# A change to a kernel

A Trainium2 kernel in raw Bass. Each change is traced through the code before it is run; then its result is given, and at the end why.

## The inputs

From the reference program:

~~~python
D_MODEL = 2048
BATCH = 1
SEQ = 256
DEPTH = 1
MIX_WIDTH = D_MODEL
ATTN_WIDTH = MIX_WIDTH // 2
REC_WIDTH = MIX_WIDTH - ATTN_WIDTH
N_ATTN_HEADS = 8
V_HEAD_DIM = ATTN_WIDTH // N_ATTN_HEADS
QK_NOPE_DIM = 128
QK_ROPE_DIM = 64
QK_HEAD_DIM = QK_NOPE_DIM + QK_ROPE_DIM
Q_LORA_RANK = 512
KV_LORA_RANK = 256
ROPE_THETA = 10000.0
Q_BLOCK = 128
N_REC_HEADS = 8
REC_HEAD_DIM = REC_WIDTH // N_REC_HEADS
CONV_WIDTH = 4
LRU_C = 8.0
N_PEER_HEADS = 8
PEER_TOPK = 16
N_KEYS = 128
N_EXPERTS = N_KEYS * N_KEYS
PEER_QUERY_DIM = 256
PEER_HALF = PEER_QUERY_DIM // 2
TOKEN_CHUNK = 128
EPS = 1e-6
OFF_CQ = 0
OFF_CKV = OFF_CQ + Q_LORA_RANK
OFF_KR = OFF_CKV + KV_LORA_RANK
OFF_XR = OFF_KR + QK_ROPE_DIM
OFF_YG = OFF_XR + REC_WIDTH
IN_COLS = OFF_YG + REC_WIDTH
DEPTH_2 = 2
GRID_W = 64
CTX_LEN = 256
D_MLSTM = D_MODEL // 2
N_MLSTM_HEADS = 4
MLSTM_HEAD_DIM = D_MLSTM // N_MLSTM_HEADS
MLSTM_CHUNK = 64
QK_CONV = 3
N_DIR = 2
D_POOL = D_MODEL - D_MLSTM
D_SGU = D_MODEL
def setup_inputs(seed=0):
    out = dict(first_inputs(seed))
    for name, value in second_inputs(seed + 1).items():
        if name != "x":
            out[name + "_2"] = value
    return out
def setup_inputs(seed=0):
    import zlib
    import numpy as np
    out = dict(_drawn_inputs(seed))
    spreads = {}
    factors = {'b_rgate': 4.877,
     'b_igate': 2.826,
     'ffn_norm_g': 7.313,
     'ctx_2': 8.0,
     'c_ctx_2': 6.251,
     'ada_b_2': 5.298,
     'conv_qk_2': 54.424,
     'b_igate_2': 64.0,
     'b_fgate_2': 3.56,
     'mh_norm_g_2': 8.0,
     'pool_scale_2': 8.0,
     'sgu_ln_g_2': 8.0,
     'sgu_ln_b_2': 45.24,
     'b_sp_2': 7.182}
    for name, (base, spread) in spreads.items():
        noise = np.random.default_rng([zlib.crc32(name.encode()), seed]).standard_normal(out[name].shape)
        drawn = base * np.exp(spread * noise) if base else spread * noise
        out[name] = __import__('jax').numpy.asarray(drawn.astype(out[name].dtype))
    for name, factor in factors.items():
        out[name] = (out[name] * factor).astype(out[name].dtype)
    return out
~~~

## The kernel

This version passes the check below. Parts that the changes do not touch are left out, as marked.

~~~python
from contextlib import ExitStack
import numpy as np
import concourse.bass as bass
from concourse import mybir
F32 = mybir.dt.float32
F32R = mybir.dt.float32r
I32 = mybir.dt.int32
U32 = mybir.dt.uint32
ALU = mybir.AluOpType
ACT = mybir.ActivationFunctionType
AX = mybir.AxisListType
P = 128
D = 2048
S = 256
TT = S // P
KD = D // P
EPS, LN_EPS = 1e-6, 1e-5
# ... lines 18 to 20 left out
QL, KVL = 512, 256
# ... lines 22 to 24 left out
GRID_W = 64
# ... lines 26 to 39 left out
ROW_AT = {row: n for n, row in enumerate(ROW_LIST)}
# ... lines 41 to 50 left out
ADA_PLACE = [("early", "xn0", "xn1", "x0", "x1")[_n % 5] for _n in range(16)]
ADA_PLACE += [("early", "xn0", "xn1")[_n % 3] for _n in range(8)]
ADA_PLACE += [("early", "xc", "xn0", "xn1")[_n % 4] for _n in range(21)]
# ... lines 54 to 62 stand in the diff
    ADA_AT["odd", _c] = (0, 1, 0, 1)
NO_ADA = (0, 0, 0, 0)
def ada_dots_until(n):
    return sum(2 if dual else 1 for _, _, dual in ADA_SEQ[:n])
LAT = (("l_q", 0), ("l_q", 1), ("l_k", 0), ("l_k", 1), ("l_g", 0), ("l_v", 0), ("l_v", 1), ("l_u", 0), ("l_u", 1),
       ("l_o", 0), ("l_o", 1), ("l_zp", 0), ("l_zp", 1), ("l_z", 0), ("l_z", 1))
LAT_HEAD = {("l_u", 1): 0, ("l_o", 0): 1, ("l_o", 1): 2, ("l_zp", 0): 3}
LO_POOL = ("l_u", "l_o", "l_zp", "l_z")
LO_BOTH = ()
def lo_engine(name, c, j):
    if name in LO_POOL:
        return "pool"
    first = (name, c) in (("l_q", 0), ("w_even", 0), ("odd", 0))
# ... lines 76 to 78 left out
for _name, _n in (("mix_g", 16), ("q_g", 4), ("kv_g", 2), ("attn_g", 8), ("rec_g", 8), ("conv_w", 32),
# ... lines 80 to 92 left out
class Plan:
    def __init__(self):
        self.unit, self.slot, self.release, self.loads = {}, {}, [], []
# ... lines 96 to 99 left out
    def units(self, name, n):
        for i in range(n):
            self.unit[name, i] = len(self.unit)
    def gemm(self, name, chunks, slots, units, width):
        for c in range(chunks):
            self.gemm_chunk(name, c, slots, units, width)
    def gemm_chunk(self, name, c, slots, units, width):
        for i in range(units):
            self.unit[name, c * units + i] = len(self.unit)
        for s in range(slots):
            self.slot[name, c, s] = len(self.loads)
            self.loads.append((name, c, s, width))
            if s < slots - 1:
# ... lines 113 to 119 stand in the diff
    def ada_slots(self, count):
        for _ in range(count):
            n = self.ada
            self.ada += 1
            self.slot["ada", n] = len(self.loads)
            self.loads.append(("ada", n, 0, 2048))
            self.release.append((("ada_dot", ada_dots_until(n + 1)),))
    def split_chunk(self, name, c, units):
        for i in range(units):
            self.unit[name, c * units + i] = len(self.unit)
        for j in range(8):
            eng = lo_engine(name, c, j)
            self.piece[name, c, j] = len(self.piece)
            self.lo[eng] += 1
            self.piece_lo.append((eng, self.lo[eng]))
            if j % 2:
                self.slot[name, c, j // 2] = len(self.loads)
                self.loads.append((name, c, j // 2, 2048))
                self.release.append(tuple(("lo_" + e, count) for e, count in self.piece_lo[-2:]))
                self.ada_slots(ADA_AT.get((name, c), NO_ADA)[j // 2])
            if j < 7:
                self.piece_used += 1
                self.piece_release.append(("piece", self.piece_used))
            else:
                self.piece_release.append(("unit", self.unit[name, (c + 1) * units - 1]))
    def split_gemm(self, name, chunks, units):
        for c in range(chunks):
            self.split_chunk(name, c, units)
    def mlstm(self, h):
        for name in ("mb", "ms"):
            for i in (2 * h, 2 * h + 1):
                self.unit[name, i] = len(self.unit)
def make_plan():
    p = Plan()
    p.units("xT", 8)
    p.gemm("in_q", 1, 4, 2, 2048)
    p.gemm("in_kv", 1, 4, 2, 4 * 320)
    p.gemm("in_x", 2, 4, 2, 2048)
    p.units("cqT", 2)
    p.units("ckvT", 1)
    p.gemm("uq", 3, 1, 2, 2048)
    p.gemm("ukv", 4, 1, 2, 1024)
    p.units("gates", 8)
    p.gemm("in_y", 2, 4, 2, 2048)
    p.units("qkT", 16)
    for step in range(2 * NH + 2):
        for name, lag in (("score", 0), ("probT", 1), ("pv", 2)):
            if 0 <= step - lag < 2 * NH:
                p.unit[name, step - lag] = len(p.unit)
        if step == REC_STEP:
            p.units("rec_ss", 1)
    for c in range(4):
# ... lines 172 to 174 left out
        else:
            for i in (2 * c - 2, 2 * c - 1):
                p.unit["fT", i] = len(p.unit)
    for h in range(PH):
        p.gemm(("pq", h), 1, 2, 1, 2048)
        if h == 0:
            for i in (6, 7):
                p.unit["fT", i] = len(p.unit)
# ... lines 183 to 191 stand in the diff
        name, c = step
        if name == "l_g":
            p.gemm("l_g", 1, 1, 1, 256)
        else:
            p.split_chunk(name, c, 2)
# ... lines 197 to 199 left out
        if step in LAT_HEAD:
            h = LAT_HEAD[step]
            for i in range(4):
                p.unit["mn", 4 * h + i] = len(p.unit)
            if h + 1 < MH:
                p.mlstm(h + 1)
        if step == ("l_zp", 1):
            p.units("rT", 4)
            p.units("yp", 4)
        if step == ("l_z", 0):
            for i in range(4):
                p.unit["yT", i] = len(p.unit)
    p.units("gb0", 4)
    p.split_chunk("w_even", 0, 2)
    for i in range(4, 8):
        p.unit["yT", i] = len(p.unit)
    for c in range(1, 4):
        p.split_chunk("w_even", c, 2)
    p.units("x3T", 8)
    for c in range(10):
        p.split_chunk("odd", c, 2)
    p.units("sp", 8)
    p.split_chunk("odd", 10, 2)
    p.units("y3T", 4)
    p.units("gb1", 4)
    p.split_chunk("odd", 11, 2)
# ... lines 226 to 234 left out
def build(nc, t, out):
    plan = make_plan()
    ctx = ExitStack()
    with ctx:
# ... lines 239 to 241 left out
        def sem(name):
            if name not in sems:
                sems[name] = ctx.enter_context(nc.semaphore(name))
            return sems[name]
# ... lines 246 to 249 left out
        HT = sb("HT", KD * S)
        XN = sb("XN", TT * D)
# ... lines 252 to 257 left out
        HI = over("hi", 4096)
        LO_EVEN = over("lo_even", 12288)
        HI_Y = over("hi_y", 12288 + 16392)
        LO_Y = over("lo_y", 12288 + 10248)
# ... lines 262 to 275 left out
        def column(name, i=0):
            at = COLS[name][0] + i
            return col[:, at:at + 1]
# ... lines 279 to 283 left out
        def st(at, n=1):
            return stat[:, at:at + n]
# ... lines 286 to 292 left out
        ht = HT[:, :].rearrange("p (k s) -> p k s", k=KD)
# ... lines 294 to 304 left out
        CQ = w(12312, 1024).rearrange("p (t n) -> p t n", t=TT)
        CKR = w(13336, 640).rearrange("p (t n) -> p t n", t=TT)
        CQT = w(13976, 1024).rearrange("p (k s) -> p k s", k=4)
        CKVT = w(15000, 512).rearrange("p (k s) -> p k s", k=2)
# ... lines 309 to 370 left out
        KC2 = w(16392, 2048).rearrange("p (j s) -> p j s", j=8)
# ... lines 372 to 379 left out
        ZP = w(12296, 2048).rearrange("p (t n) -> p t n", t=TT)
        OG = w(14344, 2048).rearrange("p (t n) -> p t n", t=TT)
        ZT = [w(14344 + 1024 * c, 1024).rearrange("p (t n) -> p t n", t=TT) for c in range(2)]
        UP = XN[:, 0:2048].rearrange("p (t n) -> p t n", t=TT)
        HM = XN[:, 2048:4096].rearrange("p (t n) -> p t n", t=TT)
# ... lines 385 to 388 left out
        WHOLE_Y = w(4096, 2048).rearrange("p (b n) -> p b n", b=4)
# ... lines 390 to 392 left out
        WHOLE = w(8192, 2048).rearrange("p (b n) -> p b n", b=4)
# ... lines 394 to 411 left out
        def ada_place(n):
# ... lines 413 to 416 left out
            full = {"xc": "x0", "cond": "x1"}.get(name, name)
            return PLACES[name], sem("ada_" + full), 16 * sum(name_ in (name, full) for name_ in ADA_PLACE[:n + 1])
        def bank(key):
            b = plan.unit[key] % BANKS
            return psum[:, 512 * b:512 * b + 512]
        def wait_unit(eng, key):
            u = plan.unit[key]
            eng.wait_ge(sem(f"bank_full{u % BANKS}"), u // BANKS + 1)
        def give(ins, key):
            u = plan.unit[key]
            ins.then_inc(sem(f"bank_free{u % BANKS}"), 1)
        def gave(eng, key):
            u = plan.unit[key]
            eng.wait_ge(sem(f"bank_free{u % BANKS}"), u // BANKS + 1)
        def chain(eng, name):
            count = [0]
            def seq(ins):
                count[0] += 1
                ins.then_inc(sem(name), 1)
                eng.wait_ge(sem(name), count[0])
# ... lines 437 to 464 left out
        def _(pool):
            nc.gpsimd.memset(XR[:, :, 0:3], 0.0).then_inc(sem("padded"), 1)
            def ada_loads(first, last):
                for n in range(first, last):
# ... lines 469 to 479 left out
                    place, full, _ = ada_place(n)
                    pool.dma_start(place, t["ada"][l, k]).then_inc(full, 16)
# ... lines 482 to 492 left out
            for n, (table, tt, j) in enumerate(ROW_LIST):
# ... lines 494 to 505 left out
                row, full, _ = row_place(n)
# ... lines 507 to 510 left out
                ).then_inc(full, 16)
            def whole_lo(name, hi, lo, whole, units):
                for i in units:
                    n = i // 2
                    pool.wait_ge(turned(name, "act"), turned_before[name] + n + 1)
                    nc.gpsimd.tensor_tensor(lo[:, 2 * i:2 * i + 2, :],
                                            whole[:, n % 2, :].rearrange("p (a s) -> p a s", a=2),
                                            hi[:, 2 * i:2 * i + 2, :], ALU.subtract).then_inc(turned(name, "pool"), 1)
# ... lines 519 to 536 left out
        def _(pe):
# ... lines 538 to 542 left out
            def close(ins, key):
                ins.then_inc(sem(f"bank_full{plan.unit[key] % BANKS}"), 1)
# ... lines 545 to 564 left out
            def token_gemm(name, chunks, lhs, slots=4, kps=4, width=512):
                for c in range(chunks):
                    token_chunk(name, c, lhs, slots, kps, width)
            def feature_chunk(name, c, rhs, before={}):
                o = [open_unit((name, 2 * c + i)) for i in range(2)]
                for s in range(4):
                    if s in before:
                        before[s]()
                    sl = slot_of(name, c, s)
                    for kk in range(4):
                        k = 4 * s + kk
                        for m4 in range(4):
                            a, b = m4 // 2, m4 % 2
                            m = nc.tensor.matmul(o[a][:, S * b:S * b + S], sl[:, kk * 512 + m4 * P:kk * 512 + m4 * P + P],
                                                 rhs[:, k, :], start=(k == 0 and b == 0), stop=(k == KD - 1 and b == 1))
                            if k == KD - 1 and b == 1:
                                close(m, (name, 2 * c + a))
                    if s < 3:
                        m.then_inc(sem("slot_used"), 1)
            def feature_gemm(name, chunks, rhs):
                for c in range(chunks):
                    feature_chunk(name, c, rhs)
# ... lines 587 to 592 left out
            def split_chunk(name, c, hi, lo, features, fresh=None, between={}):
# ... lines 594 to 622 left out
            def gate_gemm(name, rhs):
                sl = slot_of(name, 0, 0)
                o = open_unit((name, 0))
                for g in range(2):
                    for k in range(KD):
                        m = nc.tensor.matmul(o[0:8, g * S:g * S + S], sl[:, k * 16 + 8 * g:k * 16 + 8 * g + 8],
                                             rhs[:, k, :], start=(k == 0), stop=(k == KD - 1))
                close(m, (name, 0))
            def split_gates(name, lo):
                pe.wait_ge(sem("gate_w_lo"), 1)
                o = open_unit((name, 0))
                for g in range(2):
                    for k in range(KD):
                        a = k * 16 + 8 * g
                        for b, (wt, x_) in enumerate(((GATE_W[:, a:a + 8], HI), (GATE_W[:, a:a + 8], lo),
                                                      (GATE_W[:, 256 + a:264 + a], HI))):
                            m = nc.tensor.matmul(o[0:8, g * S:g * S + S], wt, x_[:, k, :],
                                                 start=(k == 0 and b == 0), stop=(k == KD - 1 and b == 2))
                close(m, (name, 0))
            def transposes(name, tiles, src, first=0):
                for i in range(first, tiles // 2):
                    o = open_unit((name, i))
                    for kk in range(2):
                        for tt in range(TT):
                            m = nc.tensor.transpose(o[:, kk * S + tt * P:kk * S + (tt + 1) * P],
                                                    src(2 * i + kk, tt), IDENT)
                    close(m, (name, i))
# ... lines 650 to 654 left out
            for tt in range(TT):
                pe.wait_ge(sem("scaled_ready"), tt + 1)
                for i in range(8):
# ... lines 658 to 661 left out
                                             SCALED[tt], start=True, stop=True)
                    if tt == TT - 1:
# ... lines 664 to 673 stand in the diff
            pe.wait_ge(sem("wg_loaded"), 16)
            pe.wait_ge(sem("xc_ready"), 8)
# ... lines 676 to 680 left out
            feature_gemm("in_y", 2, ht)
# ... lines 682 to 728 left out
            token_chunk("w_out", 0, MIX, before={1: att_turn, 2: lambda: pe.wait_ge(sem("mix_att"), 4)})
            def f_turn(c):
                def turn():
                    pe.wait_ge(sem("x1_ready"), 2 * c + 2)
                    for i in (2 * c, 2 * c + 1):
                        o = open_unit(("fT", i))
                        for kk in range(2):
                            for tt in range(TT):
                                k = 2 * i + kk
                                m = nc.tensor.transpose(o[:, kk * S + tt * P:kk * S + (tt + 1) * P],
                                                        x3[:, tt, k * P:(k + 1) * P], IDENT)
                        close(m, ("fT", i))
# ... lines 741 to 743 left out
            def head_part(h, o, b, sl, ks):
                for k in ks:
                    m = nc.tensor.matmul(o[:, S * b:S * b + S], sl[:, k * P:(k + 1) * P], ht[:, k, :],
                                         start=(k == 0 and b == 0), stop=(k == KD - 1 and b == 1))
# ... lines 748 to 758 left out
            for h in range(PH):
                o = open_unit((("pq", h), 0))
                sl = [slot_of(("pq", h), 0, 0)]
                if h == 0:
# ... lines 763 to 766 left out
                    sl.append(slot_of(("pq", h), 0, 1))
# ... lines 768 to 771 left out
                else:
# ... lines 773 to 775 left out
                    sl.append(slot_of(("pq", h), 0, 1))
                    m = head_part(h, o, 1, sl[1], range(0, 16))
# ... lines 778 to 786 stand in the diff
                pe.wait_ge(sem("diag_ready"), j + 1)
                pe.wait_ge(full, value)
# ... lines 789 to 804 left out
            def latent_chunk(name, c):
                if name == "l_g":
                    split_gates("l_g", LO_EVEN)
                else:
                    split_chunk(name, c, HI, LO_EVEN, name in ("l_q", "l_k"), fresh="x2T" if (name, c) == LAT[0] else None)
            def m_scores(h):
# ... lines 811 to 816 left out
                for i, kk in enumerate((KC2, KL2)):
# ... lines 818 to 844 left out
            y_src = lambda k, tt: UP[:, tt, k * P:(k + 1) * P] if k < 8 else HM[:, tt, (k - 8) * P:(k - 7) * P]
# ... lines 846 to 857 left out
            pe.wait_ge(sem("convs_done"), 3)
# ... lines 859 to 866 left out
            latent_chunk("l_zp", 1)
# ... lines 868 to 887 left out
                close(m, ("yp", i))
            latent_chunk("l_z", 0)
# ... lines 890 to 901 stand in the diff
                if i % 4 == 0:
                    pe.wait_ge(sem("xhat_ready"), TT * (i // 4 + 1))
# ... lines 904 to 910 left out
            split_chunk("odd", 0, HI, LO_ODD, False, fresh="x3T")
            for c in range(1, 10):
                split_chunk("odd", c, HI, LO_ODD, False)
# ... lines 914 to 923 left out
            def y3_turn(c):
                def turn():
                    pe.wait_ge(sem("y3_ready"), c + 1)
                    transposes("y3T", 4 * c + 4, lambda k, tt: U3[:, tt, k * P:(k + 1) * P], first=2 * c)
                return turn
            split_chunk("odd", 10, HI, LO_ODD, False)
# ... lines 930 to 933 left out
            split_chunk("odd", 11, HI, LO_ODD, False, between={5: y3_turn(2)})
            split_chunk("w_odd", 0, HI_3, LO_3, False, fresh="y3T", between={3: y3_turn(3)})
# ... lines 936 to 938 left out
        def _(act):
# ... lines 940 to 958 left out
            def split_T(name, scale=None, bias=None, hi=HI, whole=WHOLE, units=range(0, 8, 2)):
                for i in units:
                    n = i // 2
                    wait_unit(act, (name, i))
                    if n >= 2:
                        act.wait_ge(turned(name, "pool"), turned_before[name] + n - 1)
                    src, tmp = bank((name, i)), whole[:, n % 2, :]
                    for kk in range(2):
                        k = 2 * i + kk
                        kw = {}
                        if scale is not None:
                            kw["scale"] = scale(k)
                        if bias is not None:
                            kw["bias"] = bias(k)
                        m = A(tmp[:, kk * S:kk * S + S], src[:, kk * S:kk * S + S], ACT.Identity, **kw)
                        if kk == 0:
                            seq(m)
                    give(m, (name, i))
                    gave(act, (name, i))
                    A(hi[:, 2 * i:2 * i + 2, :], tmp.rearrange("p (a s) -> p a s", a=2), ACT.Copy)\
                        .then_inc(turned(name, "act"), 1)
            def split_hi(name, c, first=0, last=8):
                for j in range(first, last):
                    n = plan.piece[name, c, j]
                    slot = plan.slot[name, c, j // 2]
                    if j % 2 == 0:
                        act.wait_ge(sem(f"slot_full{slot % RING}"), 16 * (slot // RING + 1))
                    if n >= PIECES:
                        kind, value = plan.piece_release[n - PIECES]
                        if kind == "piece":
                            act.wait_ge(sem("piece_used"), value)
                        else:
                            act.wait_ge(sem(f"bank_full{value % BANKS}"), value // BANKS + 1)
                    at = 2048 * (slot % RING) + 1024 * (j % 2)
                    A(split[:, 2048 * (n % PIECES):2048 * (n % PIECES) + 1024], ring[:, at:at + 1024], ACT.Copy)\
                        .then_inc(sem("hi_ready"), 1)
# ... lines 995 to 1007 left out
            for n in range(2):
                A(COND1[n], COND1[n], ACT.Silu).then_inc(sem("cond_ready"), 1)
# ... lines 1010 to 1110 left out
            for i in range(8):
# ... lines 1112 to 1115 left out
                if tt == 1 and c:
                    evac_T("fT", ht, scale=lambda k: column("ffn_g", k), units=(2 * c - 2,))
            evac_T("fT", ht, scale=lambda k: column("ffn_g", k), units=(6,))
            def scores_evac(h):
# ... lines 1120 to 1127 left out
                act.sem_inc(sem(f"bank_free{plan.unit[key] % BANKS}"), 1)
# ... lines 1129 to 1138 left out
            wait_unit(act, (("pq", PH - 1), 0))
            act.dma_start(HT[:, :], t["ctxT"]).then_inc(sem("ctx_loaded"), 16)
# ... lines 1141 to 1147 stand in the diff
                m = A(ht[:, k, :], ht[:, k, :], ACT.Identity, scale=ada_v[:, 0, 16 + k, 1:2], bias=ada_v[:, 0, k, 1:2])
                m.then_inc(sem("ctx_ready"), 1)
            def gate_evac(name, at):
                wait_unit(act, (name, 0))
                o = bank((name, 0))
                seq(A(LIF[0:8, 0, at:at + S], o[0:8, 0:S], ACT.Identity, bias=column("b_i")[0:8, :]))
# ... lines 1154 to 1160 stand in the diff
                    wait_unit(act, (name, i))
# ... lines 1162 to 1173 stand in the diff
                if j == 64:
                    gate_exp(1)
                if j >= DIAGS:
                    act.wait_ge(sem("row_added"), j - DIAGS + 1)
                A(DIAG[j % DIAGS], IDENT, ACT.Copy, scale=PACT[:, j:j + 1]).then_inc(sem("diag_ready"), 1)
# ... lines 1179 to 1184 stand in the diff
            act.dma_start(POOLC, t["pool_c"]).then_inc(sem("poolc_loaded"), 16)
            for i in range(4):
                split_T("x2T", scale=lambda k: ada_v[:, 0, 16 + k, 0:1], bias=lambda k: ada_v[:, 0, k, 0:1],
                        units=(2 * i,))
                split_hi("l_q", 0, i, i + 1)
            split_hi("l_q", 0, 4, 8)
# ... lines 1191 to 1210 left out
            def value_chunk(c):
                for i in (2 * c, 2 * c + 1):
                    wait_unit(act, ("l_v", i))
                    m = A(VL[:, i % 2, 2 * c:2 * c + 2, 0:MD], bank(("l_v", i)).rearrange("p (a s) -> p a s", a=2),
                          ACT.Copy)
                    give(m, ("l_v", i))
                    gave(act, ("l_v", i))
# ... lines 1218 to 1234 left out
            def conv_silu(dst, count):
                act.wait_ge(sem("conv_ready"), count)
                A(dst, dst, ACT.Silu).then_inc(sem("convs_done"), 1)
# ... lines 1238 to 1241 left out
            def z_chunk(c):
                for i in (2 * c, 2 * c + 1):
                    wait_unit(act, ("l_z", i))
                    if i == 0:
                        act.wait_ge(sem("og_used"), 1)
# ... lines 1247 to 1250 left out
            def latent_hi(name, c, evac=None):
                if name == "l_g":
                    slot = plan.slot["l_g", 0, 0]
                    act.wait_ge(sem(f"slot_full{slot % RING}"), 16 * (slot // RING + 1))
                    A(GATE_W[:, 0:256], ring[:, 2048 * (slot % RING):2048 * (slot % RING) + 256], ACT.Copy)\
                        .then_inc(sem("gate_w_hi"), 1)
                else:
                    split_hi(name, c, 0, 4)
                if evac is not None:
                    evac(LAT[LAT.index((name, c)) - 1][1])
                if name != "l_g":
                    split_hi(name, c, 4, 8)
            l_u = lat_evac(UP, "l_u", ACT.Copy, "up_ready")
            l_o = lat_evac(OG, "l_o", ACT.Sigmoid, "og_ready")
            l_zp = lat_evac(ZP, "l_zp", ACT.Silu, "zp_ready")
            latent_hi("l_q", 1)
            latent_hi("l_k", 0)
            conv_silu(QL2, 16)
            latent_hi("l_k", 1)
            latent_hi("l_g", 0)
            latent_hi("l_v", 0)
            gate_rows_l(0)
            conv_silu(KL2, 24)
            latent_hi("l_v", 1, value_chunk)
            latent_hi("l_u", 0, value_chunk)
            act.wait_ge(sem("guard_sum"), 1)
            A(GROWS[0:8, 0:2, 0:S], GROWS[0:8, 0:2, S:2 * S], ACT.Exp, scale=-1.0).then_inc(sem("rows_ready"), 1)
            latent_hi("l_u", 1, l_u)
            dec_exps(0)
            l_u(1)
            latent_hi("l_o", 0)
            dec_exps(1)
            l_o(0)
            latent_hi("l_o", 1)
            dec_exps(2)
# ... lines 1286 to 1298 stand in the diff
                m = A(RT[:, 2 * i:2 * i + 2, :], bank(("rT", i)), ACT.Copy)
                give(m, ("rT", i))
                gave(act, ("rT", i))
                act.sem_inc(sem("rT_ready"), 1)
            latent_hi("l_z", 0)
            latent_hi("l_z", 1, z_chunk)
            split_T("yT", hi=HI_Y, whole=WHOLE_Y, units=(0, 2))
            wait_unit(act, ("yT", 3))
            act.dma_start(COND_LAT[1], t["cond"][0:1].to_broadcast([P, D])).then_inc(sem("cond_loaded"), 16)
            split_hi("w_even", 0, 0, 3)
            z_chunk(1)
            for i in range(4):
                wait_unit(act, ("gb0", i))
                m = A(GBC[:, 512 * i:512 * i + 512], bank(("gb0", i)), ACT.Copy)
                give(m, ("gb0", i))
# ... lines 1314 to 1322 stand in the diff
            split_hi("w_even", 2)
            last_sums(w(9216, 1024))
            split_hi("w_even", 3)
            split_hi("odd", 0, 0, 3)
# ... lines 1327 to 1335 left out
            split_T("x3T", scale=lambda k: fold[:, k:k + 1], bias=lambda k: fold[:, 16 + k:17 + k])
            def odd_evac(c):
                for tt in range(TT):
# ... lines 1339 to 1346 left out
                    else:
                        m = A(to, bank(("odd", i)), ACT.Copy if c < 8 else ACT.Silu)
# ... lines 1349 to 1354 left out
            split_hi("odd", 0, 3, 8)
            act.wait_ge(sem("cond_loaded"), 80)
            A(COND_LAT[2], COND_LAT[2], ACT.Silu).then_inc(sem("cond_ready"), 1)
# ... lines 1358 to 1397 left out
        def _(dve):
            seq = chain(dve, "dve_done")
            V = nc.vector
            TS, STT, TT_ = V.tensor_scalar, V.scalar_tensor_tensor, V.tensor_tensor
            def rstd(dst, src, n, eps, at=240):
                m = dst.shape[1]
                v, t_, y = st(at, m), st(at + max(m, 8), m), st(at + 2 * max(m, 8), m)
                seq(TS(v, src, 1.0 / n, eps, ALU.mult, ALU.add))
                seq(V.tensor_single_scalar(y.bitcast(I32), v.bitcast(I32), 1, ALU.logical_shift_right))
                seq(TS(y.bitcast(I32), y.bitcast(I32), -1.0, 1597463007.0, ALU.mult, ALU.add))
                seq(TS(v, v, -0.5, None, ALU.mult))
                for step in range(3):
                    seq(TT_(t_, y, y, ALU.mult))
                    seq(TT_(t_, t_, v, ALU.mult))
                    seq(STT(y if step < 2 else dst, t_, 1.5, y, ALU.add, ALU.mult))
# ... lines 1413 to 1430 left out
            def split_T(name, lo, scale=None, bias=None, hi=HI, whole=WHOLE, units=range(1, 8, 2)):
                for i in units:
                    n = i // 2
                    wait_unit(dve, (name, i))
                    src, tmp = bank((name, i)), whole[:, 2 + n % 2, :]
                    for kk in range(2):
                        k = 2 * i + kk
                        part, o = src[:, kk * S:kk * S + S], tmp[:, kk * S:kk * S + S]
                        if scale is not None:
                            m = TS(o, part, scale(k), bias(k), ALU.mult, ALU.add)
                        else:
                            m = V.tensor_copy(o, part)
                        if kk == 0:
                            seq(m)
                    give(m, (name, i))
                    gave(dve, (name, i))
                    t2 = tmp.rearrange("p (a s) -> p a s", a=2)
                    seq(V.tensor_copy(hi[:, 2 * i:2 * i + 2, :], t2))
                    TT_(lo[:, 2 * i:2 * i + 2, :], t2, hi[:, 2 * i:2 * i + 2, :], ALU.subtract)\
                        .then_inc(turned(name, "dve"), 1)
            ada_done = [0]
            def ada_dots(count):
                for _ in range(count):
# ... lines 1454 to 1456 left out
                    w_, full, value = ada_place(n)
                    dve.wait_ge(full, value)
# ... lines 1459 to 1481 left out
            for l in range(2):
                at = COLS["ada_b"][0] + 48 * l + 16
                TS(col[:, at:at + 16], col[:, at:at + 16], 1.0, None, ALU.add).then_inc(sem("ada_bias"), 1)
            dve.wait_ge(sem("const_loaded"), 16)
            for tt in range(TT):
                dve.wait_ge(sem("xss_ready"), tt + 1)
                rstd(st(2 + tt), st(tt), D, EPS)
                TS(SCALED[tt], IDENT, st(2 + tt), None, ALU.mult).then_inc(sem("scaled_ready"), 1)
            evac_T("xT", ht, scale=lambda k: column("mix_g", k))
# ... lines 1491 to 1494 left out
            for tt in range(TT):
                seq(TS(ang[:, 32 * tt:32 * tt + 32], const("freq"), st(10 + tt), None, ALU.mult))
            MAGIC = 12582912.0
            for part, shift in ((64, 0.0), (0, 0.25)):
                r = trig[:, part:part + 64]
                seq(TS(turns, ang, float(1.0 / (2 * np.pi)), shift, ALU.mult, ALU.add))
                seq(TS(turns, turns, MAGIC, None, ALU.add))
                seq(TS(turns, turns, -MAGIC, None, ALU.add))
                seq(STT(r, turns, -6.28125, ang, ALU.mult, ALU.add))
                seq(STT(r, turns, -0.0019340515136718750, r, ALU.mult, ALU.add))
                seq(STT(r, turns, -float(2 * np.pi - 6.28125 - 0.0019340515136718750), r, ALU.mult, ALU.add))
                seq(TS(r, r, float(2 * np.pi * shift), 3.1415925, ALU.add, ALU.min))
                seq(TS(r, r, -3.1415925, None, ALU.max))
            dve.sem_inc(sem("angles_ready"), 1)
            dve.wait_ge(sem("softplus_ln"), 1)
            seq(TS(st(28, 8), column8("lam"), -1.0, 0.0, ALU.mult, ALU.max))
            seq(TT_(st(28, 8), st(28, 8), st(20, 8), ALU.add))
            seq(TS(st(36, 8), st(28, 8), RG_C, None, ALU.mult))
            seq(TS(st(28, 8), st(28, 8), -RG_C, None, ALU.mult))
            dve.sem_inc(sem("decay_rate"), 1)
            dve.wait_ge(sem("ada_bias"), 2)
# ... lines 1516 to 1553 stand in the diff
                for a in range(1, 4):
                    m = STT(xc3[:, j, :], XR[:, j, a:a + S], column("conv_w", 8 * a + j), xc3[:, j, :], ALU.mult, ALU.add)
                    if a < 3:
# ... lines 1557 to 1581 left out
            for tt in range(TT):
                q, k, kr, raw = qr4[:, tt], kv4[:, tt, :, 0:DN], kr4[:, tt], CKR[:, tt, KVL:KVL + DR]
# ... lines 1584 to 1603 left out
            TS(TMP, TMP, 1.0e-30, None, ALU.max).then_inc(sem("mult_sq"), 1)
# ... lines 1605 to 1661 left out
            for tt in range(TT):
                TS(AO[:, tt, :], AO[:, tt, :], st(14 + tt), None, ALU.mult).then_inc(sem("ao_ready"), 1)
# ... lines 1664 to 1759 left out
            def dots(tt, first, last):
                for j in range(first, last):
                    row, full, value = row_place(ROW_AT["u", tt, j])
                    dve.wait_ge(full, value)
                    c = tt * P + j
                    V.tensor_tensor_reduce(out=row, in0=row, in1=xn3[:, tt, :], scale=1.0,
                                           scalar=0.0, op0=ALU.mult, op1=ALU.add, accum_out=PACT[:, c:c + 1])\
                        .then_inc(sem("row_used"), 1)
# ... lines 1768 to 1770 left out
            def conv_unit(name, i, dst, c0, per=1):
                key, half = (name, i // per), i % per
                if half == 0:
                    wait_unit(dve, key)
                x_, y = bank(key)[:, S * half:S * half + S], dst[:, i, :]
                seq(TS(y, x_, column("conv_qk", 16 + c0 + i), None, ALU.mult))
                seq(STT(y[:, 1:S], x_[:, 0:S - 1], column("conv_qk", c0 + i), y[:, 1:S], ALU.mult, ALU.add))
                m = STT(y[:, 0:S - 1], x_[:, 1:S], column("conv_qk", 32 + c0 + i), y[:, 0:S - 1], ALU.mult, ALU.add)
                if half == per - 1:
                    give(m, key)
                    gave(dve, key)
                    dve.sem_inc(sem("conv_ready"), per)
                else:
                    seq(m)
            def row_weights(part, a, b):
                dve.wait_ge(sem("gelu_ready"), part + 1)
                TT_(PACT[:, a:b], PACT[:, a:b], PGATE[:, a:b], ALU.mult).then_inc(sem("weights_ready"), 1)
            topk(0, 0)
            dots(0, 0, 2)
            topk(1, 0)
            dots(0, 2, 12)
            topk(2, 0)
            dots(0, 12, 20)
            topk(3, 0)
            dots(0, 20, 30)
            topk(4, 0)
# ... lines 1797 to 1804 stand in the diff
            dots_done(96)
            dots(0, 96, 100)
            row_weights(0, 0, 96)
            dots(0, 100, P)
            dots_done(P)
            dots(1, 0, 2)
            row_weights(1, 96, P)
            dots(1, 2, 10)
            topk(1, 1)
            dots(1, 10, 20)
# ... lines 1815 to 1821 stand in the diff
            for c in range(4):
                a = slice(512 * c, 512 * c + 512)
# ... lines 1824 to 1829 left out
            dve.wait_ge(sem("weights_ready"), 3)
            for j in range(P):
                row, full, value = row_place(ROW_AT["v", 1, j])
                dve.wait_ge(full, value)
# ... lines 1834 to 1844 left out
            for i in range(4):
                split_T("x2T", LO_EVEN, scale=lambda k: ada_v[:, 0, 16 + k, 0:1], bias=lambda k: ada_v[:, 0, k, 0:1],
                        units=(2 * i + 1,))
                if i == 0:
                    split_lo("l_q", 0, first=0, last=2)
                else:
                    split_lo("l_q", 0, first=i + 1, last=i + 2)
            split_lo("l_q", 0, first=5, last=8)
            split_lo("l_q", 1, [("l_q", i, QL2, 0, 2) for i in range(4)])
            split_lo("l_k", 0, [("l_q", i, QL2, 0, 2) for i in range(4, 8)])
            split_lo("l_k", 1, [("l_k", i, KL2, 8, 2) for i in range(4)])
            slot = plan.slot["l_g", 0, 0]
            dve.wait_ge(sem("gate_w_hi"), 1)
            TT_(GATE_W[:, 256:512], ring[:, 2048 * (slot % RING):2048 * (slot % RING) + 256],
                GATE_W[:, 0:256], ALU.subtract).then_inc(sem("gate_w_lo"), 1)
# ... lines 1860 to 1945 left out
            def head_out(n):
                h, d = n // 2, n % 2
                for tt in range(TT):
# ... lines 1949 to 1951 left out
                    seq(TS(st(200), o[:, MD:MD + 1], -1.0, guard(h, d, tt), ALU.mult, ALU.max))
                    seq(TS(st(200), o[:, MD:MD + 1], st(200), None, ALU.max))
                    seq(V.reciprocal(st(200), st(200)))
                    dst = HM[:, tt, h * MD:(h + 1) * MD]
                    if d == 0:
                        m = TS(dst, o[:, 0:MD], st(200), None, ALU.mult)
# ... lines 1958 to 1974 left out
            dve.wait_ge(sem("mhg_loaded"), 32)
            def heads(ap):
                return ap.rearrange("p (h n) -> p h n", h=MH)
# ... lines 1978 to 1987 stand in the diff
                seq(TT_(junk, y, y, ALU.mult))
                seq(V.tensor_reduce(st(205, 4), heads(junk), AX.X, ALU.add))
# ... lines 1990 to 1996 stand in the diff
                wait_unit(dve, ("yp", i))
                a = slice(512 * pair, 512 * pair + 512)
                m = TT_(UP[:, tt, a], bank(("yp", i)), ZP[:, tt, a], ALU.mult)
                give(m, ("yp", i))
# ... lines 2001 to 2006 stand in the diff
                for tt in range(TT):
                    y = HM[:, tt, 512 * c:512 * c + 512]
                    seq(TT_(y, y, ZT[c][:, tt, :], ALU.mult))
                if c == 0:
                    split_lo("w_even", 0, first=0, last=3)
            dve.sem_inc(sem("y_ready"), 1)
            split_lo("w_even", 0, first=3, last=4)
            split_T("yT", LO_Y, hi=HI_Y, whole=WHOLE_Y, units=(5, 7))
            dve.wait_ge(sem("cond_ready"), 4)
            split_lo("w_even", 0, first=4, last=8)
            def post(name, n, gb, junk, early):
                for i in range(8):
# ... lines 2019 to 2022 left out
                    if i == 6:
                        seq(V.tensor_reduce(st(270, 2), st(264, 6).rearrange("p (t c) -> p t c", t=2), AX.X, ALU.add))
                        seq(TS(st(278, 2), st(270, 2), 1.0 / (3 * D), None, ALU.mult))
                        TS(st(270, 2), st(270, 2), -1.0 / 1536, None, ALU.mult).then_inc(sem("ln_mean"), 1)
# ... lines 2027 to 2055 left out
            def ln_means():
                seq(V.tensor_reduce(st(280, 2), st(256, 8).rearrange("p (t c) -> p t c", t=2), AX.X, ALU.add))
                TS(st(280, 2), st(280, 2), -1.0 / D, None, ALU.mult).then_inc(sem("ln_mean"), 1)
# ... lines 2059 to 2073 left out
            for a in (slice(0, D // 2), slice(D // 2, D)):
                for tt in range(TT):
                    TS(x3[:, tt, a], x3[:, tt, a], st(282 + tt), st(280 + tt), ALU.mult, ALU.add).then_inc(sem("xhat_ready"), 1)
# ... lines 2077 to 2159 left out
def constants():
    p = np.arange(P)
    upto = np.where(p[:, None] <= p[None, :], 0.0, NEG)
    after = np.where(p[:, None] >= p[None, :], 0.0, NEG)
# ... lines 2164 to 2166 left out
    for g, win in enumerate(POOL_WINDOWS):
        for r in range(P // GRID_W):
            for i in range(GRID_W):
                lo, hi = max(i - win // 2, 0), min(i + win - 1 - win // 2, GRID_W - 1)
# ... lines 2171 to 2242 left out
~~~

## The check

Each version is built for the chip and then run in the instruction-level simulator with its race detector on. The run must end, and the outputs must be finite and agree with the reference within bounds. A version can fail by a data race, a semaphore race, a deadlock, NaN or inf, wrong values, a read of memory that it has not written, or a refusal by the build. The simulator fills memory that was never written with NaN and refuses most reads of bytes that still belong to an earlier tile.

## Change 1, to the kernel above

~~~diff
--- before.py
+++ after.py
@@ -54,9 +54,10 @@
 ADA_PLACE += [("early", "cond")[_n % 2] for _n in range(3)]
 ADA_LAT = len(ADA_PLACE)
 ADA_AT = {}
-for _step in (("l_q", 0), ("l_q", 1), ("l_k", 0), ("l_k", 1), ("l_v", 0), ("l_v", 1)):
+ADA_AT["l_q", 0] = (0, 0, 0, 1)
+for _step in (("l_q", 1), ("l_k", 0), ("l_k", 1), ("l_v", 0), ("l_v", 1)):
     ADA_AT[_step] = (1, 1, 1, 0)
-ADA_AT["l_g", 0] = (2,)
+ADA_AT["l_g", 0] = (4,)
 for _c in range(4):
     ADA_AT["w_even", _c] = ((0, 0, 1, 1), (1, 1, 1, 1), (1, 1, 1, 0), (1, 1, 1, 0))[_c]
 for _c in range(1, 9):
@@ -113,7 +114,8 @@
                 self.used += 1
                 self.release.append((("slot_used", self.used),))
             else:
-                self.release.append((self.full(self.unit[name, (c + 1) * units - 1]),))
+                self.release.append((self.full(self.unit[name, (c + 1) * units - 1]) if name != "l_g"
+                                     else ("gate_w_lo", 1),))
             self.ada_slots(ADA_AT.get((name, c), NO_ADA)[s])
     def full(self, u):
         return f"bank_full{u % BANKS}", u // BANKS + 1
@@ -183,9 +185,9 @@
         else:
             p.units(("psc", h - 1), 1)
     p.units(("psc", PH - 1), 1)
+    p.gemm("c_v", 2, 4, 2, 2048)
+    p.gemm("c_g", 1, 1, 1, 256)
     p.gemm("c_k", 2, 4, 2, 2048)
-    p.gemm("c_g", 1, 1, 1, 256)
-    p.gemm("c_v", 2, 4, 2, 2048)
     p.units("vacc", 4)
     p.units("x2T", 8)
     for step in LAT:
@@ -664,10 +666,12 @@
                         close(m, ("xT", i))
             token_chunk("in_q", 0, ht, before={s: turn_ready("xT", s) for s in range(4)})
             token_chunk("in_kv", 0, ht, width=320)
-            feature_gemm("in_x", 2, ht)
-            pe.wait_ge(sem("cq_ready"), TT)
-            transposes("cqT", 4, lambda k, tt: CQ[:, tt, k * P:(k + 1) * P])
-            transposes("ckvT", 2, lambda k, tt: CKR[:, tt, k * P:(k + 1) * P])
+            def c_turn():
+                pe.wait_ge(sem("cq_ready"), TT)
+                transposes("cqT", 4, lambda k, tt: CQ[:, tt, k * P:(k + 1) * P])
+                transposes("ckvT", 2, lambda k, tt: CKR[:, tt, k * P:(k + 1) * P])
+            feature_chunk("in_x", 0, ht)
+            feature_chunk("in_x", 1, ht, before={3: c_turn})
             pe.wait_ge(sem("cT_ready"), 3)
             token_gemm("uq", 3, CQT, slots=1)
             token_gemm("ukv", 4, CKVT, slots=1, kps=2)
@@ -778,9 +782,9 @@
                 close(m, (("pq", h), 0))
             head_scores(PH - 1)
             pe.wait_ge(sem("ctx_ready"), KD)
+            token_gemm("c_v", 2, ht)
+            gate_gemm("c_g", ht)
             feature_gemm("c_k", 2, ht)
-            gate_gemm("c_g", ht)
-            token_gemm("c_v", 2, ht)
             o = [open_unit(("vacc", c)) for c in range(4)]
             for j in range(P):
                 row, full, value = row_place(ROW_AT["v", 0, j])
@@ -890,12 +894,14 @@
             pe.wait_ge(sem("y_ready"), 1)
             transposes("yT", 8, y_src)
             latent_chunk("l_z", 1)
-            def ym_turn():
-                pe.wait_ge(sem("y_ready"), 2)
-                transposes("yT", KD, y_src, first=4)
+            def ym_turn(first):
+                def turn():
+                    pe.wait_ge(sem("y_ready"), 2)
+                    transposes("yT", 2 * first + 4, y_src, first=first)
+                return turn
             pe.wait_ge(sem("ada_dot"), ADA0_DOTS)
             gate_rows("gb0", 0)
-            split_chunk("w_even", 0, HI_Y, LO_Y, False, fresh="yT", between={4: ym_turn})
+            split_chunk("w_even", 0, HI_Y, LO_Y, False, fresh="yT", between={2: ym_turn(4), 3: ym_turn(6)})
             for c in range(1, 4):
                 split_chunk("w_even", c, HI_Y, LO_Y, False)
             for i in range(8):
@@ -1141,7 +1147,6 @@
             def gate_exp(tt):
                 act.wait_ge(sem("topd_ready"), tt + 1)
                 A(PGATE[:, tt * P:(tt + 1) * P], PGATE[:, tt * P:(tt + 1) * P], ACT.Exp).then_inc(sem("tope_ready"), 1)
-            gate_exp(0)
             act.wait_ge(sem("ada_dot"), ADA0_DOTS)
             act.wait_ge(sem("ctx_loaded"), 16)
             for k in range(KD):
@@ -1154,7 +1159,6 @@
                 m = A(LIF[0:8, 1, at:at + S], o[0:8, S:2 * S], ACT.Identity, bias=column("b_f")[0:8, :])
                 give(m, (name, 0))
                 gave(act, (name, 0))
-            gate_evac("c_g", 0)
             def value_evac(name, dst):
                 for i in range(4):
                     c, tt = i // 2, i % 2
@@ -1162,12 +1166,13 @@
                     m = A(dst[:, tt, 2 * c:2 * c + 2, 0:MD], bank((name, i)).rearrange("p (a s) -> p a s", a=2), ACT.Copy)
                     give(m, (name, i))
                 gave(act, (name, 3))
+            gate_exp(0)
             value_evac("c_v", VC)
-            act.wait_ge(sem("conv_ready"), 8)
-            A(KC2, KC2, ACT.Silu).then_inc(sem("convs_done"), 1)
+            gate_evac("c_g", 0)
             for part, (a, b) in enumerate(((0, 96), (96, P))):
                 act.wait_ge(sem("dots_ready"), part + 1)
                 A(PACT[:, a:b], PACT[:, a:b], ACT.Gelu).then_inc(sem("gelu_ready"), 1)
+            wait_unit(act, ("c_k", 3))
             for j in range(P):
                 if j in (0, 96):
                     act.wait_ge(sem("weights_ready"), 1 if j == 0 else 2)
@@ -1179,6 +1184,8 @@
             act.wait_ge(sem("dots_ready"), 3)
             act.dma_start(COND_LAT[0], t["cond"][0:1].to_broadcast([P, D])).then_inc(sem("cond_loaded"), 16)
             A(PACT[:, P:2 * P], PACT[:, P:2 * P], ACT.Gelu).then_inc(sem("gelu_ready"), 1)
+            act.wait_ge(sem("conv_ready"), 8)
+            A(KC2, KC2, ACT.Silu).then_inc(sem("convs_done"), 1)
             act.wait_ge(sem("cond_loaded"), 48)
             A(COND_LAT[0], COND_LAT[0], ACT.Silu).then_inc(sem("cond_ready"), 1)
             act.wait_ge(sem("xlat_ready"), 5)
@@ -1286,13 +1293,14 @@
             l_o(1)
             latent_hi("l_zp", 0)
             dec_exps(3)
+            split_hi("l_zp", 1, 0, 4)
             wait_unit(act, ("ms", 7))
             act.dma_start(w(4096, 2048), t["pool_w"]).then_inc(sem("poolw_loaded"), 16)
             wait_unit(act, ("mn", 15))
             act.dma_start(MHG, t["mh_g"].to_broadcast([P, 1024])).then_inc(sem("mhg_loaded"), 16)
             act.dma_start(PSC, t["pool_s"].to_broadcast([P, 1024])).then_inc(sem("mhg_loaded"), 16)
             l_zp(0)
-            latent_hi("l_zp", 1)
+            split_hi("l_zp", 1, 4, 8)
             l_zp(1)
             for i in range(4):
                 wait_unit(act, ("rT", i))
@@ -1314,9 +1322,9 @@
                 gave(act, ("gb0", i))
                 act.sem_inc(sem("gb_ready"), 1)
             split_hi("w_even", 0, 3, 4)
+            split_T("yT", hi=HI_Y, whole=WHOLE_Y, units=(4, 6))
             act.wait_ge(sem("cond_loaded"), 64)
             A(COND_LAT[1], COND_LAT[1], ACT.Silu).then_inc(sem("cond_ready"), 1)
-            split_T("yT", hi=HI_Y, whole=WHOLE_Y, units=(4, 6))
             split_hi("w_even", 0, 4, 8)
             split_hi("w_even", 1, 0, 4)
             split_hi("w_even", 1, 4, 8)
@@ -1516,38 +1524,41 @@
             dve.wait_ge(sem("cond_ready"), 2)
             ada_dots(ADA_FIRST["in"])
             dve.wait_ge(sem("c_raw"), 4)
+            seq(TS(st(6, 2), st(6, 2), float(QL // KVL), None, ALU.mult))
+            rstd(st(12, 4), st(4, 4), QL, EPS)
             for tt in range(TT):
-                rstd(st(12), st(4 + tt), QL, EPS)
-                seq(TS(CQ[:, tt, :], CQ[:, tt, :], st(12), None, ALU.mult))
-                rstd(st(13), st(6 + tt), KVL, EPS)
-                seq(TS(CKR[:, tt, 0:KVL], CKR[:, tt, 0:KVL], st(13), None, ALU.mult))
+                seq(TS(CQ[:, tt, :], CQ[:, tt, :], st(12 + tt), None, ALU.mult))
+                seq(TS(CKR[:, tt, 0:KVL], CKR[:, tt, 0:KVL], st(14 + tt), None, ALU.mult))
                 dve.sem_inc(sem("cq_ready"), 1)
             dve.wait_ge(sem("padded"), 1)
+            def c_evac():
+                for i in range(2):
+                    wait_unit(dve, ("cqT", i))
+                    for kk in range(2):
+                        k = 2 * i + kk
+                        m = TS(CQT[:, k, :], bank(("cqT", i))[:, kk * S:kk * S + S], column("q_g", k), None, ALU.mult)
+                        if kk == 0:
+                            seq(m)
+                    give(m, ("cqT", i))
+                    gave(dve, ("cqT", i))
+                    dve.sem_inc(sem("cT_ready"), 1)
+                wait_unit(dve, ("ckvT", 0))
+                for k in range(2):
+                    m = TS(CKVT[:, k, :], bank(("ckvT", 0))[:, k * S:k * S + S], column("kv_g", k), None, ALU.mult)
+                    if k == 0:
+                        seq(m)
+                give(m, ("ckvT", 0))
+                gave(dve, ("ckvT", 0))
+                dve.sem_inc(sem("cT_ready"), 1)
             for i in range(4):
                 if i % 2 == 0:
                     ada_dots(ADA_FIRST[f"in_x{i // 2}"])
+                if i == 2:
+                    c_evac()
                 wait_unit(dve, ("in_x", i))
                 m = V.tensor_copy(XR[:, 2 * i:2 * i + 2, 3:3 + S], bank(("in_x", i)).rearrange("p (a s) -> p a s", a=2))
                 give(m, ("in_x", i))
                 gave(dve, ("in_x", i))
-            for i in range(2):
-                wait_unit(dve, ("cqT", i))
-                for kk in range(2):
-                    k = 2 * i + kk
-                    m = TS(CQT[:, k, :], bank(("cqT", i))[:, kk * S:kk * S + S], column("q_g", k), None, ALU.mult)
-                    if kk == 0:
-                        seq(m)
-                give(m, ("cqT", i))
-                gave(dve, ("cqT", i))
-                dve.sem_inc(sem("cT_ready"), 1)
-            wait_unit(dve, ("ckvT", 0))
-            for k in range(2):
-                m = TS(CKVT[:, k, :], bank(("ckvT", 0))[:, k * S:k * S + S], column("kv_g", k), None, ALU.mult)
-                if k == 0:
-                    seq(m)
-            give(m, ("ckvT", 0))
-            gave(dve, ("ckvT", 0))
-            dve.sem_inc(sem("cT_ready"), 1)
             ada_dots(ADA_FIRST["conv"])
             for j in range(8):
                 seq(TS(xc3[:, j, :], XR[:, j, 0:S], column("conv_w", j), column("conv_b", j), ALU.mult, ALU.add))
@@ -1797,8 +1808,6 @@
             dots(0, 30, 36)
             gates(0)
             dots(0, 36, 48)
-            for i in range(8):
-                conv_unit("c_k", i, KC2, 8, 2)
             dots(0, 48, 72)
             topk(0, 1)
             dots(0, 72, 96)
@@ -1815,7 +1824,10 @@
             topk(2, 1)
             dots(1, 20, 34)
             topk(3, 1)
-            dots(1, 34, 72)
+            for i in range(8):
+                dots(1, 34 + 3 * i, 37 + 3 * i)
+                conv_unit("c_k", i, KC2, 8, 2)
+            dots(1, 58, 72)
             gates(1)
             dots(1, 72, P)
             dots_done(2 * P)
@@ -1978,10 +1990,10 @@
             def all_of(ap, n):
                 return ap.unsqueeze(2).to_broadcast([P, MH, n])
             for tt in range(TT):
+                seq(TT_(HM[:, tt, :], HM[:, tt, :], OG[:, tt, :], ALU.mult))
+            dve.sem_inc(sem("og_used"), 1)
+            def head_norm(tt):
                 y, junk = HM[:, tt, :], w(20496, 1024)
-                seq(TT_(y, y, OG[:, tt, :], ALU.mult))
-                if tt == 1:
-                    dve.sem_inc(sem("og_used"), 1)
                 seq(V.tensor_reduce(st(201, 4), heads(y), AX.X, ALU.add))
                 seq(TS(st(201, 4), st(201, 4), 1.0 / MD, None, ALU.mult))
                 seq(TT_(heads(y), heads(y), all_of(st(201, 4), MD), ALU.subtract))
@@ -1990,7 +2002,7 @@
                 rstd(st(205, 4), st(205, 4), MD, LN_EPS)
                 seq(TT_(heads(y), heads(y), all_of(st(205, 4), MD), ALU.mult))
                 seq(TT_(y, y, MHG, ALU.mult))
-            dve.wait_ge(sem("mhg_loaded"), 32)
+            head_norm(0)
             dve.wait_ge(sem("zp_ready"), 1)
             for i in range(4):
                 tt, pair = i // 2, i % 2
@@ -2001,6 +2013,7 @@
                 gave(dve, ("yp", i))
                 seq(TT_(UP[:, tt, a], UP[:, tt, a], PSC[:, a], ALU.mult))
             dve.sem_inc(sem("y_ready"), 1)
+            head_norm(1)
             split_T("yT", LO_Y, hi=HI_Y, whole=WHOLE_Y, units=(1, 3))
             for c in range(2):
                 dve.wait_ge(sem("zt_ready"), c + 1)
~~~

### Trace

1. Hunks in order.
- ADA_AT: `l_q 0` becomes (0,0,0,1), `l_g` becomes (4,).
- The `l_g` slot release becomes `("gate_w_lo", 1)`.
- Plan order c_k, c_g, c_v becomes c_v, c_g, c_k, and PE follows.
- cqT/ckvT transposes move inside `in_x` chunk 1 at s=3.
- yT 4..7 transposes split over `between` 2 and 3 of `w_even` 0.
- Act: `gate_exp(0)`, `gate_evac`, the KC2 Silu, the first `l_zp 1` split and the yT(4,6) split move; a wait on c_k 3 is added.
- DVE: one rstd of width 4, `c_evac` moved, c_k convolutions moved into dots(1), head norm split around the UP work, one `mhg_loaded` wait deleted.

2. ADA totals. Old: 6·3+2 = 20 slots. New: 1+5·3+4 = 20. Plan numbering of later ada slots is unchanged after l_v. `gemm_chunk` indexes `ADA_AT[...][s]` with s=0 for l_g, so a one-element tuple is legal. The DVE line that consumes these dots after `gate_w_lo` is left out; nothing printed fixes it at 2.

3. Could the l_g slot be overwritten too early? Its readers are Act's copy to `GATE_W[:, 0:256]` (then `gate_w_hi`) and DVE's subtract, which waits `gate_w_hi` and increments `gate_w_lo`. PE's `split_gates` reads only GATE_W. The increment follows both ring reads, so the new release covers them.

4. c_v/c_g/c_k banks. Taking 8 banks, c_k 0..3 reuse the banks of the four units preceding c_v 1: psc and pq units, and c_v 0 for c_k 3. Act evacuates c_v without needing c_k. vacc 0..3 reuse c_v 1, 2, 3 and c_g. All are freed by Act before the DIAG loop, so PE can open the accumulators while DVE still holds c_k. x2T 0..3 reuse c_k 0..3, freed by the convolutions DVE performs before `dots(1, 58, 72)`. No cycle there.

5. Does Act deadlock with DVE on `gate_exp(0)`? Act now first waits ADA0_DOTS and `ctx_loaded`. In the old order DVE reached c_k after `gates(0)` with only `dots(0, 36, 48)` printed between, and c_k needed `ctx_ready`; hence the dots were already counted before `gates(0)`. PE c_v needs only `ctx_ready`. Act then serves topd 1, c_v, c_g and gelu; DVE's `row_weights(0, ...)` follows. The chain ends.

6. HT reuse. c_k is now the last reader of HT. Its unit 3 closes on k=15, a=1, b=1, the final matmul of the chunk, and matmuls complete in program order by the Trainium skill on TensorE. `wait_unit(act, ("c_k", 3))` stands before the DIAG loop, covering any DIAG or later write over HT.

7. Dots ranges: i=0 gives 34..37, i=4 gives 46..49, i=7 gives 55..58, then 58..72. No gap. `conv_unit(..., 2)` adds 2 at each odd half: conv_ready = 8 after i=7. The Silu waits 8 and is still the first `convs_done`; QL2 follows at 16. PE's `convs_done` ≥ 3 keeps its meaning.

8. Early part. Units are in_x 12..15, cqT 16, 17, ckvT 18; PE opens 14, 15 at the chunk's start, then 16..18, in plan order. Banks 0, 1, 2 were in_q 0, 1 and in_kv 0, already raw-evacuated before `c_raw` 4. The open in_x accumulations lie in banks 6, 7, so the transposes' bit clearing cannot reach them. DVE gives cq_ready before waiting in_x, copies in_x 0, 1, then `c_evac`, then in_x 2, 3. cT_ready reaches 3. CQT and CKVT coexisted with XR before (the convolutions read XR afterwards), so the move exposes no overlap.

9. rstd width 4: scratch is st(240,4), st(248,4), st(256,4), disjoint. st(6,2) doubles, and (2·sum)/512 = sum/256, so the KV statistic is right. dst 12..15: 12, 13 for CQ, 14, 15 for CKR, matching `st(12 + tt)` and `st(14 + tt)`. The attention use of st(14+tt) on AO comes later on the same engine. Each step is wrapped in seq.

10. yT turns. first=4: tiles 12, range(4, 6); first=6: tiles 16, range(6, 8). yT 4, 5 reuse l_z 2, 3; yT 6, 7 reuse gb0 0, 1. Act provides pieces 0..2, z_chunk(1), then gb0, before piece 3. DVE supplies lo 0..2, then y_ready 2, then lo 3, then units 5, 7. Whether `between` fires before or after its piece, neither side waits backwards. Act's yT(4,6) now precedes the Silu feeding cond_ready 4; DVE waits for that only after units 5, 7, so no loop closes.

11. `split_hi("l_zp", 1, 0, 4)` before `wait_unit ms 7`. Its pieces need releases from l_zp 0 or earlier, and PE finishes those without Act's l_zp(0) evacuation; dec_exps(3) already precedes it. The same split-before-evacuate form exists in `latent_hi("l_u", 1, l_u)`. It closes.

12. Head norm. Is MHG read before loading? An earlier `dve.wait_ge(sem("mhg_loaded"), 32)` stands just above `def heads`, so the deleted one was a repeat. `og_used` fires after both OG products, both seq-completed. y_ready 1 now comes before head_norm(1); PE's first transposes read k < 8, which is UP, while norm 1 touches HM, and y_ready 2 follows it.

13. Does anything released by y_ready 1 overwrite norm 1's operands? With `over` offsets less 12288, HI_Y spans w 16392..20488 and LO_Y 10248..14344; WHOLE_Y is 4096..6144, ZT 14344..16392. The junk is 20496..21520, clear of all. MHG's address is left out. It is loaded only after mn 15, unlike the pool_w at 4096, so it sits over some buffer that mn frees; nothing printed puts it under HI_Y, LO_Y, GBC or COND_LAT[1]. ZP (12296..14344) is consumed before y_ready 1, before units 4..7 fill LO_Y's upper half.

14. Weighing: no printed line gives a certain fault. The riskiest new access is head_norm(1) running beside the yT splits and the gb0 evacuation; the offsets clear its junk and HM, and the retained `mhg_loaded` wait covers the load, leaving MHG's unseen address as the residual doubt (a data race if it fails). The forecast is a pass.

Verdict before the run: it passes the check (chance of passing: 71 in 100).

### Result

The version passed the check. It also gave the right result on a Trainium2 chip.

## Why change 1 passed

A near version failed with a data race:

~~~text
RaceCondition: Single-core race (core 0)
WRITE(HT) without proper synchronization with prior op READ(HT) which is PE instruction #1200, but this WRITE is only synchronized with PE instructions through #1132.
Prior Instruction I-4559 :  PE Matmult out=[dt.float32@psum_set+1280:[[4096, 128], [1, 256]]] in=[dt.float32@HT_set:[[4096, 128], [1, 256]], dt.float32@ring_set+384:[[8192, 128], [1, 128]]] start_tensor_calc=False stop_tensor_calc=False tile_size=(128, 128) tile_position=(0, 0) 
[cut]
~~~

From that version to this one:

~~~diff
--- before.py
+++ after.py
@@ -1173,4 +1173,5 @@
                 act.wait_ge(sem("dots_ready"), part + 1)
                 A(PACT[:, a:b], PACT[:, a:b], ACT.Gelu).then_inc(sem("gelu_ready"), 1)
+            wait_unit(act, ("c_k", 3))
             for j in range(P):
                 if j in (0, 96):
~~~

The riskiest place is the reuse of HT. `token_gemm("c_v", 2, ht)` used to be the last reader of HT, and Act waited for its end in `value_evac`. Now `feature_gemm("c_k", 2, ht)` reads last, and `value_evac` and `gate_evac` wait only for `c_v` and `c_g`, while `gate_exp` waits for no unit of PE. `wait_unit(act, ("c_k", 3))` before the `DIAG` loop closes the gap: that unit's `close` is on the last matmul of the gemm, and the Trainium skill on TensorE says matmuls complete in program order.

The near version lacks only that line. Its write to HT is ordered only through PE #1132, so the read of HT by #1200 may still be under way. The numbers fit `#1132` as the last `c_g` matmul: 68 later is the 64 of `c_k` chunk 0 plus four, thus k=0, m4=3, b=1 of chunk 1. The message shows the same: ring +384, `start_tensor_calc=False`, HT at its start. The writer is likely Act's first `DIAG` copies; the message does not name it, and DIAG's address is left out. The deciding rule, from code and message: a write over HT must wait for its last reader. In the kernel before the change the wait on `c_v` 3 gave this; in the changed one the wait on `c_k` 3 does.

The trace in hindsight. The forecast was right. Step 6 decided it: it named `c_k` as the new last reader and the added wait as the cover, which the near run confirms. Step 2 (the consuming DVE dots), step 5 (what `gates(0)` holds) and step 13 (the base of `over`, MHG's address) rested on left-out lines. The result settles these doubts for the printed version: no race on MHG was reported, and the run ended with right values with the ADA slots at 20 before and 20 after. Step 6 left open whether DIAG lies in HT; the message shows that some write does, and DIAG stays likely.

To carry over. When gemms that share an input are reordered, find the new last reader of that buffer and check that the engine overwriting it waits for that reader's closing matmul, not for the former last one.
